# A change to a kernel

A Trainium2 kernel in raw Bass. Each change is traced through the code before it is run; then its result is given, and at the end why.

## The inputs

From the reference program:

~~~python
D_MODEL = 1024
BATCH = 1
SEQ = 512
DEPTH = 2
GRID_W = 64
CTX_LEN = 256
HEAD_DIM = 64
BRANCH_W = 256
N_BRANCH = 4
A_Q_HEADS = 4
A_KV_HEADS = 2
D_Q_HEADS = 4
D_KV_HEADS = 2
FNET_GROUPS = 4
SGU_GROUPS = 4
GROUP_W = 64
CHUNK = 128
Q_BLOCK = 128
WINDOW = 128
ROPE_BASE = 10000.0
EPS = 1e-6
KV_W = 128
IN_SIZES = (BRANCH_W, KV_W, KV_W, BRANCH_W,
            BRANCH_W, KV_W, KV_W, BRANCH_W,
            BRANCH_W, BRANCH_W,
            BRANCH_W, BRANCH_W, BRANCH_W)
IN_W = 9 * BRANCH_W + 4 * KV_W
CHUNK_2 = 64
ROPE_THETA = 10000.0
NORM_EPS = 1e-6
F32 = jnp.float32
SSM_HEAD_DIM = 64
SSM_HEADS = D_MODEL // SSM_HEAD_DIM
SSM_INNER = SSM_HEADS * SSM_HEAD_DIM
SSM_STATE = 128
SSM_GROUPS = 2
CONV_WIDTH = 4
SSM_CONV_CH = SSM_INNER + 2 * SSM_GROUPS * SSM_STATE
DIFF_HEAD_DIM = 64
DIFF_HEADS = D_MODEL // (2 * DIFF_HEAD_DIM)
DIFF_WIDTH = DIFF_HEADS * 2 * DIFF_HEAD_DIM
EVEN_SIZES = (SSM_INNER, SSM_CONV_CH, SSM_HEADS, DIFF_WIDTH, DIFF_WIDTH, DIFF_WIDTH)
def setup_inputs(seed=0):
    out = dict(first_inputs(seed))
    for name, value in second_inputs(seed + 1).items():
        if name != "x":
            out[name + "_2"] = value
    return out
def setup_inputs(seed=0):
    import zlib
    import numpy as np
    out = dict(_drawn_inputs(seed))
    spreads = {}
    factors = {'ctx': 3.239,
     'norm_w': 6.703,
     'qn_a': 8.0,
     'kn_a': 8.0,
     'qn_d': 8.0,
     'kn_d': 8.0,
     'sink_d': 8.0,
     'b_sp': 8.0,
     'b_merge': 8.0,
     'norm_mix_2': 20.873,
     'ev_conv_b_2': 58.688,
     'ev_d_skip_2': 200.0,
     'ev_gate_norm_2': 64.0,
     'ev_subln_2': 64.0,
     'od_lam_re_2': 64.0,
     'od_lam_im_2': 37.272,
     'od_log_step_2': 42.32,
     'od_b_re_2': 54.544,
     'od_b_im_2': 54.12,
     'od_c_re_2': 53.008,
     'od_c_im_2': 54.224,
     'od_d_skip_2': 64.0,
     'od_b_glu_2': 200.0,
     'od_q_norm_2': 200.0,
     'od_kv_norm_2': 200.0,
     'norm_ffn_2': 34.674,
     'norm_final_2': 186.497,
     'ev_lambdas_2': 3.704}
    for name, (base, spread) in spreads.items():
        noise = np.random.default_rng([zlib.crc32(name.encode()), seed]).standard_normal(out[name].shape)
        drawn = base * np.exp(spread * noise) if base else spread * noise
        out[name] = jnp.asarray(drawn.astype(out[name].dtype))
    for name, factor in factors.items():
        out[name] = (out[name] * factor).astype(out[name].dtype)
    return out
~~~

## The kernel

This version passes the check below. Parts that the changes do not touch are left out, as marked.

~~~python
import concourse.bass as bass
from concourse import mybir
from contextlib import ExitStack
import numpy as np
F32 = mybir.dt.float32
I32 = mybir.dt.int32
F32R = mybir.dt.float32r
ACT = mybir.ActivationFunctionType
ALU = mybir.AluOpType
AX = mybir.AxisListType
P = 128
D = 1024
KD = D // P
SEQ = 512
CTX = 256
TOK = SEQ + CTX
XT_TILES = SEQ // P
TILES = TOK // P
DEPTH = 2
PANEL = 256
EPS = 1e-6
NEG = -3.0e38
BANK = 512
# ... lines 24 to 42 left out
        self.at, self.n = {}, 0
# ... lines 44 to 61 left out
def win_jobs(l):
    tiles = TILES if l == 0 else XT_TILES
    jobs = []
    for panel, kind in enumerate(WIN_KINDS):
        if kind in ("q", "z", "u"):
            jobs += [(panel, kind, m, "dve" if kind == "q" else "act") for m in range(2)]
        elif kind == "kv":
            jobs += [(panel, "k", 0, "dve")]
            jobs += [(panel, "vt", t, "dve") for t in range(TILES)]
        else:
            jobs += [(panel, kind, t, "dve" if kind == "f" else "act") for t in range(tiles)]
# ... lines 73 to 81 stand in the diff
    for _h, _k in enumerate(HALVES):
        GEMMS += [(f"up{_n}{_h}", [2] * _k), (f"down{_n}{_h}", [1] * KD)]
    if _n == 0:
        GEMMS += [("od_in", [2, 2, 2, 2, 2]), ("od_low", [4, 4, 12]), ("glu", [4]), ("od_out", [2] * 4)]
WHOLE = ("ada", "od_in", "od_low", "glu", "od_out")
PANEL0, JOB0, DONE, SPLITS, IS_SPLIT = {}, {}, [], [], []
for _name, _counts in GEMMS:
# ... lines 89 to 95 stand in the diff
           "mix1", "odin", "s5w", "s5s", "s5o", "nq", "nkv", "odlow", "mla", "glu", "odout", "ffn1", "up10", "down10", "up11",
           "down11", "final"]
ENDED = {name: n + 1 for n, name in enumerate(STAGES)}
NORMS = [("l0", 8), ("l1", 8), ("mix0", 8), ("gate", 8), ("ffn0", 8), ("mix1", 8), ("q", 3), ("kv", 2),
         ("ffn1", 8), ("final", 8)]
NORM0 = {n: sum(k for _, k in NORMS[:i]) for i, (n, _) in enumerate(NORMS)}
NORMI = {n: i for i, (n, _) in enumerate(NORMS)}
def attention_units(l):
    units = [(b, t, h) for b in range(2) for t in range(XT_TILES) for h in range(4)]
    if l == 0:
        units += [(b, t, h) for b in range(2) for t in range(XT_TILES, TILES) for h in range(4)]
# ... lines 107 to 116 left out
def build(nc, xt, ctxt, cvec, pack1, pack_c, w_fnet, w_ada, w_in, w_br, w_merge, w_out,
          pos, pack2, s5_bc, ev_w_in, ev_w_out, od_w_in, w_glu, w_uq, w_ukv, od_w_out, ffn_gate, ffn_up, ffn_down, out):
    ctx = ExitStack()
    with ctx:
        def sem(name):
            return ctx.enter_context(nc.semaphore(name))
        psum = ctx.enter_context(nc.psum_tensor("psum", [P, 8 * BANK], F32))
        where, placed = [0], [0]
# ... lines 125 to 137 left out
        def take(*shape, at=None):
            if at is None:
                at = where[0]
                where[0] += -(-int(np.prod(shape)) // 16) * 16
            return place(at, shape, F32)
# ... lines 143 to 149 left out
        brs = take(KD, PANEL)
        brs_at = where[0] - KD * PANEL
        sil = take(KD, 2)
        ada = take(DEPTH, 3, KD, 2)
# ... lines 154 to 156 left out
        h_at = where[0]
        h_parts = parts(KD, TOK, at=(h_at, h_at + KD * TOK))
        mrg_parts = parts(KD, TOK, at=(h_at, h_at + KD * TOK))
        where[0] = h_at + 2 * KD * TOK
        gate = take(4, 2, TOK)
        gate_at = where[0] - 8 * TOK
        mrg_at = where[0]
        qk = take(6, TOK)
        vv = take(2, TILES, P)
        mrg = take(KD, TOK, at=mrg_at)
        U = take(2, TOK, at=brs_at)
        otok = take(2, 2 * P, at=brs_at + 2 * TOK)
        gs = take(2, TOK, at=where[0])
# ... lines 170 to 175 stand in the diff
            ap = pk1[:, a:a + n]
            if len(shape) > 1:
# ... lines 178 to 183 left out
        ada_first = [take(KD, PANEL, at=h_at + n * 2048) for n in range(6)] + [take(KD, PANEL, at=gate_at + n * 2048) for n in range(2)]
        sq1, rs1, ts1 = take(2, TOK, at=mrg_at), take(TOK, at=mrg_at + 2 * TOK), take(2, TOK, at=mrg_at + 3 * TOK)
        q_sq, q_rs, t1 = take(3, TOK, at=w_at), take(3 * TOK, at=w_at + 3 * TOK), take(3, TOK, at=w_at + 6 * TOK)
        cs_x, cs_c = take(XT_TILES, 2, SEQ, at=w_at), take(2, 2 * CTX, at=w_at + 7168)
# ... lines 188 to 264 left out
        NORM_AT = {name: (sq1, rs1, ts1) if name in ("l0", "l1") else (sq3, rs3, None) if name in ("q", "kv") else (sq2, rs2, ts2)
                   for name, _ in NORMS}
        u_dram = nc.dram_tensor("u_steps", (SEQ, SEQ), F32, kind="Internal").ap()
        ident, ones = c1("ident"), c1("ones")
        ident2, ones2 = c2("ident"), c2("ones")
        c_loaded = sem("c_loaded")
        x_loaded = sem("x_loaded")
# ... lines 272 to 284 stand in the diff
        silu_ready = sem("silu_ready")
# ... lines 286 to 288 left out
        win_free = {"act": sem("win_free_act"), "dve": sem("win_free_dve")}
# ... lines 290 to 404 left out
        def panel(q):
            return q % 2, 16 * (q // 2 + 1)
        def slot_view(s, k, n):
            return ring[:, s, 0:k * n].rearrange("p (k n) -> p k n", k=k)
        def split_view(q, k, n):
            s = (SPLITS[q] - 1) % 2
            return [w[:, s, 0:k * n].rearrange("p (k n) -> p k n", k=k) for w in w_parts]
# ... lines 412 to 420 stand in the diff
                q0 = PANEL0[stage]
                per = DONE[q0 + 1] - (DONE[q0 - 1] if q0 else 0)
                for s in range(2):
                    free(q0 + s)
                    sp.dma_start(slot_view((q0 + s) % 2, k, n), src(0, s)).then_inc(panel_loaded[(q0 + s) % 2], 16)
                with sp.Fori(1, iters) as i:
                    for s in range(2):
                        if IS_SPLIT[q0]:
                            sp.wait_ge(panel_split, i * 2 + (SPLITS[q0 + s] - 2))
                        else:
                            sp.wait_ge(gemm_done, i * per + (DONE[q0 + s] - per))
                        sp.dma_start(slot_view((q0 + s) % 2, k, n), src(i, s)).then_inc(panel_loaded[(q0 + s) % 2], 16)
            def load_panel(q, dst, src):
                free(q)
                sp.dma_start(dst, src).then_inc(panel_loaded[q % 2], 16)
            def cols_of(w):
                v = w.rearrange("(k p) n -> p k n", p=P)
                return lambda i, s: v[:, :, bass.ds(i * 2 * PANEL + s * PANEL, PANEL)]
            sp.dma_start(xT[:, :, 0:SEQ], xt).then_inc(x_loaded, 16)
            sp.dma_start(xT[:, :, SEQ:TOK], ctxt).then_inc(x_loaded, 16)
# ... lines 441 to 447 stand in the diff
                    for g in range(2):
# ... lines 449 to 478 stand in the diff
                        else:
                            sp.wait_ge(panel_split, i * 4 + (SPLITS[q0 + r] - 2))
                        sp.dma_start(slot_view(s, KD, PANEL), mg_v[:, :, bass.ds(i * PANEL + r * D, PANEL)])\
                            .then_inc(panel_loaded[s], 16)
                merge_turn(0, True)
                with sp.Fori(1, 4) as i:
                    merge_turn(i, False)
                stream(f"wout{l}", cols_of(w_out[l]), KD, PANEL, 2)
            def cols2(w, k0=0):
                v = w.rearrange("(k p) n -> p k n", p=P)
                return lambda i, s: v[:, :, bass.ds(i * 2 * PANEL + s * PANEL, PANEL)]
            after(sp, "merge1")
            sp.dma_start(pk2, pack2).then_inc(pack2_loaded, 16)
            ev_v = ev_w_in[0].rearrange("(k p) n -> p k n", p=P)
            stream("ev_zx", lambda i, s: ev_v[:, :, bass.ds(i * 2 * PANEL + s * PANEL, PANEL)], KD, PANEL, 5)
# ... lines 494 to 526 left out
            sp.wait_ge(final_ready, 8)
            sp.dma_start(out, hT).then_inc(out_stored, 16)
            sp.wait_ge(out_stored, 16)
        @block.tensor
        def _(pe):
            mm = nc.tensor.matmul
            ones_now = [ones]
            def ready(q):
                s, n = panel(q)
                pe.wait_ge(panel_loaded[s], n)
                return s
            def turn_ready(q, i):
                s, n = panel(q)
                pe.wait_ge(panel_loaded[s], i * 16 + n)
                return s
            def split_ready(q, k=KD, n=PANEL, i=None):
                pe.wait_ge(panel_split, SPLITS[q] if i is None else i + SPLITS[q])
                return split_view(q, k, n)
# ... lines 545 to 559 left out
            def ada_job(p, w):
                for m in range(2):
                    o = 7 * BANK + 64 + 4 * p + 2 * m
# ... lines 563 to 568 stand in the diff
                before = {e: sum(1 for j in win_jobs(0) if j[3] == e) if l else 0 for e in freed}
# ... lines 570 to 581 stand in the diff
                        last = product(psum[:, b:b + SEQ], weights, lambda part, k: h_parts[part][:, k, 0:SEQ])
                        if l == 0 or kind == "k":
# ... lines 584 to 587 left out
            def qk_norm(l):
                for b in range(2):
# ... lines 590 to 593 left out
                    for t in range(3):
                        if l == 0 or t == 2:
                            last = mm(psum[:, 3 * BANK + t * CTX:3 * BANK + (t + 1) * CTX], c1("block_ones"),
# ... lines 597 to 603 left out
            def attention(l):
                units = attention_units(l)
                base = UNITS0[l]
                def scores(u):
                    b, t, h = units[u]
                    first, n_x, _ = unit_keys(b, t)
# ... lines 610 to 635 left out
                def mix(u):
                    b, t, h = units[u]
                    blocks = unit_keys(b, t)[2]
# ... lines 639 to 647 stand in the diff
                                  vv[:, b, blk, 64 * (h // 2):64 * (h // 2) + 64], start=j == 0, stop=j == len(blocks) - 1)
                    last.then_inc(mixed, 1)
# ... lines 650 to 658 left out
            def fourier(l):
                for pr in range(2):
                    for c, m in enumerate(("cos_c", "nsin_c")):
# ... lines 662 to 668 stand in the diff
                        for t in range(XT_TILES):
# ... lines 670 to 676 stand in the diff
                    last.then_inc(dft_time, 1)
                pe.wait_ge(fnet_w_copied, l + 1)
                for pr in range(2):
# ... lines 680 to 683 left out
                    if l == 0:
                        for c in range(2):
                            last = mm(psum[:, o + BANK:o + BANK + CTX], wfc[:, pr, c, :], ff[:, pr, c, SEQ:TOK],
                                      start=c == 0, stop=c == 1)
                    last.then_inc(dft_done, 1)
            def spatial(l):
                for pr in range(2):
                    for m in range(TILES if l == 0 else XT_TILES):
# ... lines 692 to 697 left out
            def merge(l):
                q0 = PANEL0[f"merge{l}"]
                width = TOK if l == 0 else SEQ
                def turn(i, first):
                    for r in range(4):
                        w = split_ready(q0 + r, i=i * 4)
                        for m in range(2):
                            n = 2 * r + m
                            if n >= 2 or not first:
                                pe.wait_ge(merge_used, i * 8 + (32 * l + n - 1))
                            o = m * 4 * BANK
                            weights = lambda part, k: w[part][:, k, m * P:(m + 1) * P]
# ... lines 710 to 717 stand in the diff
                                if l == 0:
                                    last = mm(psum[:, o + 3 * BANK:o + 3 * BANK + CTX], lw, gate[:, r, k, SEQ:TOK],
# ... lines 720 to 724 left out
            def wout(l):
                q0 = PANEL0[f"wout{l}"]
                def turn(i, first):
                    for s in range(2):
                        w = split_ready(q0 + s, i=i * 2)
                        for m in range(2):
# ... lines 731 to 733 left out
                            elif n == 0:
# ... lines 735 to 744 left out
            pe.wait_ge(pack_loaded, 16 * 9)
            for l in range(DEPTH):
# ... lines 747 to 756 stand in the diff
                qk_norm(l)
                stage_end("pe", pe)
# ... lines 759 to 764 left out
                merge(l)
# ... lines 766 to 1105 left out
        def _(act):
# ... lines 1107 to 1109 left out
            f(sil, sil, ACT.Silu).then_inc(silu_ready, 1)
            act.wait_ge(x_loaded, 32)
# ... lines 1112 to 1121 left out
            def shift(l):
                for k in range(KD):
                    act.wait_ge(scaled, KD * l + k + 1)
                    for a, (lo, hi) in enumerate(((0, SEQ), (SEQ, TOK))):
                        last = f(h_parts[0][:, k, lo:hi], ts1[:, k % 2, lo:hi], ACT.Identity, bias=ada[:, l, 0, k, a:a + 1])
# ... lines 1127 to 1130 left out
                    f(mrg_parts[0][:, k, 0:width], mrg[:, k, 0:width], ACT.Copy).then_inc(mrg_high, 1)
            def win(l):
# ... lines 1133 to 1139 stand in the diff
                        br = {2: 0, 5: 1, 7: 2, 10: 3}[p]
                        last = f(gate[:, br, m, 0:width], psum[:, b:b + width], ACT.Silu)
                    elif kind == "u":
# ... lines 1143 to 1145 left out
                    last.then_inc(win_free["act"], 1)
# ... lines 1147 to 1206 left out
            def merge(l):
                width = TOK if l == 0 else SEQ
                bm = c1("b_merge", DEPTH, 4, KD)
                def turn(i, first):
                    for r in range(4):
                        for m in range(2):
                            n = 2 * r + m
                            act.wait_ge(gemm_done, i * 8 + (JOB0[f"merge{l}"] + n + 1))
# ... lines 1215 to 1217 left out
                            f(gs[:, m, 0:width], psum[:, o:o + width], ACT.Sigmoid,
                              bias=bm[:, l, r, bass.ds(i * 2 + m, 1)]).then_inc(gate_sig, 1)
# ... lines 1220 to 1240 left out
            def ev_zx():
                for n in range(8):
                    act.wait_ge(gemm_done, JOB0["ev_zx"] + n + 1)
# ... lines 1244 to 1286 left out
            def ev_qkv():
# ... lines 1288 to 1291 left out
                for n in range(16):
                    act.wait_ge(gemm_done, JOB0["ev_qk"] + n + 1)
# ... lines 1294 to 1296 left out
                for n in range(16):
                    act.wait_ge(gemm_done, JOB0["ev_v"] + n + 1)
# ... lines 1299 to 1342 left out
            def ffn_up_(n, h):
                base = KF * n + h * HALVES[0]
                def turn(i, first):
                    for m in range(2):
                        act.wait_ge(gemm_done, i * 4 + (JOB0[f"up{n}{h}"] + m + 1))
# ... lines 1348 to 1350 left out
                    for m in range(2):
                        act.wait_ge(hid_raw, i * 2 + (base + m + 1))
                        f(hid_parts[0][:, bass.ds(i * 2 + m, 1), :].rearrange("p o n -> p (o n)"), th[:, m, :], ACT.Copy).then_inc(hid_high, 1)
# ... lines 1354 to 1361 left out
            def od_in():
# ... lines 1363 to 1372 left out
                for n in range(10):
                    act.wait_ge(gemm_done, JOB0["od_in"] + n + 1)
# ... lines 1375 to 1401 left out
            def od_low():
                for h in range(MLAH):
                    act.wait_ge(gemm_done, JOB0["od_low"] + h + 1)
                    f(qm[0:96, h, :], psum[0:96, (h % 4) * BANK:(h % 4 + 1) * BANK], ACT.Copy).then_inc(qm_raw, 1)
                for n in range(12):
                    act.wait_ge(gemm_done, JOB0["od_low"] + 8 + n + 1)
# ... lines 1408 to 1412 left out
            def glu():
                for m in range(4):
                    act.wait_ge(gemm_done, JOB0["glu"] + m + 1)
# ... lines 1416 to 1426 left out
        @block.vector
# ... lines 1428 to 1438 stand in the diff
                                             op0=ALU.add, op1=ALU.mult))
            def norm(name, width, dim):
# ... lines 1441 to 1446 stand in the diff
                order(v.reciprocal(rs[:, 0:width], rs[:, 0:width]))
# ... lines 1448 to 1454 stand in the diff
                    for a, (lo, hi) in enumerate(((0, SEQ), (SEQ, TOK))):
                        last = v.scalar_tensor_tensor(out=h_parts[1][:, k, lo:hi], in0=ts1[:, k % 2, lo:hi], scalar=ada[:, l, 0, k, a:a + 1],
                                                      in1=h_parts[0][:, k, lo:hi].bitcast(F32), op0=ALU.add, op1=ALU.subtract)
                    return last
                for k in range(KD + 1):
                    if k < KD:
                        for a, (lo, hi) in enumerate(((0, SEQ), (SEQ, TOK))):
# ... lines 1462 to 1467 left out
            def split_merged(l):
                width = TOK if l == 0 else SEQ
                for k in range(KD):
                    dve.wait_ge(mrg_high, KD * l + k + 1)
# ... lines 1472 to 1481 stand in the diff
                    if kind in ("q", "k"):
                        t = 3 * br + (m if kind == "q" else 2)
                        last = v.tensor_copy(qk[:, t, 0:width], psum[:, b:b + width])
                    elif kind == "vt":
                        last = v.tensor_copy(vv[:, br, m, :], psum[:, b + P:b + PANEL])
# ... lines 1487 to 1492 stand in the diff
                rc = q_rs[:, 3 * SEQ:3 * TOK].rearrange("p (t n) -> p t n", t=3)
                t_x = t1[:, 0:3, 0:SEQ]
                for b in range(2):
                    n = 2 * l + b
                    dve.wait_ge(qk_summed, n + 1)
                    lo = 0 if l == 0 else 2 * CTX
                    v.tensor_scalar(q_rs[:, 0:3 * SEQ], psum[:, 0:3 * SEQ], 1.0 / 64, EPS, ALU.mult, ALU.add)
                    v.tensor_scalar(q_rs[:, 3 * SEQ + lo:3 * TOK], psum[:, 3 * SEQ + lo:3 * TOK], 1.0 / 64, EPS,
                                    ALU.mult, ALU.add).then_inc(qk_var, 1)
# ... lines 1502 to 1518 left out
            def attention(l):
                units = attention_units(l)
                base = UNITS0[l]
                def maxes(u):
                    b, t, h = units[u]
                    first, n_x, blocks = unit_keys(b, t)
# ... lines 1525 to 1555 left out
                for u in range(len(units) + 2):
# ... lines 1557 to 1560 left out
                    if u >= 2:
                        outputs(u - 2)
# ... lines 1563 to 1572 stand in the diff
                    dve.wait_ge(dft_done, 2 * l + pr + 1)
                    g = gate[:, 2, pr, 0:width]
                    v.tensor_tensor(g, psum[:, 2 * pr * BANK:2 * pr * BANK + width], g, ALU.mult)
            def spatial(l):
                tiles = TILES if l == 0 else XT_TILES
                for pr in range(2):
# ... lines 1579 to 1582 left out
                    order(v.tensor_tensor(w.rearrange("p (m c) -> p m c", m=tiles),
                                          psum[:, o:o + tiles * P].rearrange("p (m c) -> p m c", m=tiles), b, ALU.add))
# ... lines 1585 to 1587 left out
            def merge(l):
                width = TOK if l == 0 else SEQ
                def turn(i):
                    for r in range(4):
                        for m in range(2):
# ... lines 1593 to 1595 left out
                            acc = mrg[:, bass.ds(i * 2 + m, 1), 0:width].rearrange("p o n -> p (o n)")
                            if r == 0:
                                v.tensor_tensor(acc, gs[:, m, 0:width], y, ALU.mult).then_inc(merge_used, 1)
                            else:
# ... lines 1600 to 1603 left out
                                v.tensor_tensor(acc, acc, tmp[:, m, 0:width], ALU.add).then_inc(merge_added, 1)
                with dve.Fori(0, 4) as i:
                    turn(i)
            def wout(l):
                with dve.Fori(0, 2) as i:
                    for n in range(4):
                        dve.wait_ge(gemm_done, i * 4 + (JOB0[f"wout{l}"] + n + 1))
# ... lines 1611 to 1668 left out
            def ev_zx():
                taps = c2("conv_w", 12, 4)
                for n in range(12):
                    b = ((8 + n) % 6) * BANK
                    dve.wait_ge(gemm_done, JOB0["ev_zx"] + 8 + n + 1)
# ... lines 1674 to 1715 left out
            def ssd_heads():
                tri = c2("tri").unsqueeze(1).broadcast_to([P, NCH, P])
                ch = lambda a: a.rearrange("p (c t) -> p c t", c=NCH)
                def mask(h):
# ... lines 1720 to 1722 left out
                    v.tensor_tensor(ch(tm[:, h % 2, :]), ch(bcs[:, h % 2, :]), tri, ALU.add).then_inc(masked, 1)
# ... lines 1724 to 1742 left out
            def ev_qkv():
                l4 = c2("lambdas", 2, 2, 64)
                order(v.tensor_tensor(lam_products, l4[:, :, 0, :], l4[:, :, 1, :], ALU.mult))
                v.tensor_reduce(lamw[:, 0:2], lam_products, AX.X, ALU.add).then_inc(lam_dot, 1)
# ... lines 1747 to 1752 left out
                for n in range(16):
# ... lines 1754 to 1757 left out
                    v.tensor_tensor(qk2[:, n, :], qk2[:, n, :], swp, ALU.add).then_inc(roped, 1)
# ... lines 1759 to 1803 left out
            def subln():
                r = vd.rearrange("p c n -> p (c n)")
                order(v.tensor_scalar(cols[:, 16:17], c2("subln"), 1.0 - LAM_INIT, None, ALU.mult))
                for h in range(8):
                    dve.wait_ge(sub_summed, h + 1)
                    v.tensor_scalar(r[:, h * SEQ:(h + 1) * SEQ], psum[:, h * BANK:(h + 1) * BANK], 1.0 / P, EPS, ALU.mult, ALU.add).then_inc(sub_var, 1)
# ... lines 1810 to 1819 left out
                for n in range(KD):
                    dve.wait_ge(gemm_done, JOB0["ev_out"] + KD + n + 1)
                    v.tensor_tensor(xT[:, n, 0:SEQ], psum[:, n * BANK:(n + 1) * BANK], xT[:, n, 0:SEQ], ALU.add)
            def residual(stage, per, banks, signal, iters):
                with dve.Fori(0, iters) as i:
                    for n in range(banks):
                        dve.wait_ge(gemm_done, i * per + (JOB0[stage] + n + 1))
                        x = xT[:, bass.ds(i * banks + n, 1), 0:SEQ].rearrange("p o n -> p (o n)")
                        v.tensor_tensor(x, psum[:, n * BANK:(n + 1) * BANK], x, ALU.add).then_inc(signal, 1)
            def ffn_up_(n, h):
                base = KF * n + h * HALVES[0]
                tile = lambda part, i, m: hid_parts[part][:, bass.ds(i * 2 + m, 1), :].rearrange("p o n -> p (o n)")
                def turn(i):
                    for m in range(2):
                        dve.wait_ge(gate_silu, i * 2 + (base + m + 1))
                        dve.wait_ge(gemm_done, i * 4 + (JOB0[f"up{n}{h}"] + 2 + m + 1))
# ... lines 1836 to 1844 left out
            def od_in():
# ... lines 1846 to 1878 left out
                def turn_by(re_out, im_out, re, im, c, s, ns):
                    order(tt(tw[:, 0], re, wide(c), ALU.mult))
                    order(tt(tw[:, 1], im, wide(s), ALU.mult))
                    tt(re_out, tw[:, 0], tw[:, 1], ALU.add).then_inc(dve_order, 1)
                    order.n += 1
                    dve.wait_ge(dve_order, order.n)
# ... lines 1885 to 1928 left out
            def s5_states():
# ... lines 1930 to 1936 left out
                v.tensor_tensor_scan(flat(s_in), flat(r8), flat(zz), 0.0, ALU.mult, ALU.add).then_inc(s5_rot_ready, 1)
# ... lines 1938 to 1942 left out
            def s5_outputs():
                for t in range(4):
                    dve.wait_ge(y_turned, t + 1)
                    v.scalar_tensor_tensor(out=yg[:, t, :], in0=uT[:, t, :], scalar=c2("s5_skip")[:, t:t + 1],
                                           in1=psum[:, (4 + t) * BANK:(5 + t) * BANK], op0=ALU.mult, op1=ALU.add).then_inc(s5_skipped, 1)
            def od_low():
                r = slice(0, 96)
                for h in range(MLAH):
# ... lines 1951 to 1953 left out
                    v.tensor_tensor(qm[r, h, :], qm[r, h, :], swm[r], ALU.add).then_inc(qm_roped, 1)
# ... lines 1955 to 1977 left out
        def _(pool):
            g = nc.gpsimd
            g.memset(wf, 0.0).then_inc(fnet_zeroed, 1)
            g.memset(zero, 0.0).then_inc(zeroed, 1)
            pool.wait_ge(zeroed, 1)
            def split(s, n, raw_slot, loads, number):
                raw, high, low = ring[:, raw_slot, 0:n], w_parts[0][:, s, 0:n], w_parts[1][:, s, 0:n]
                pool.wait_ge(panel_loaded[raw_slot], loads)
                g.tensor_tensor(high, raw, zero.broadcast_to([P, n]), ALU.add).then_inc(panel_high, 1)
                pool.wait_ge(panel_high, number)
                g.tensor_tensor(low, raw, high.bitcast(F32), ALU.subtract).then_inc(panel_split, 1)
            def splits(stage, n, count):
                q0 = PANEL0[stage]
                number = SPLITS[q0]
                per = DONE[q0 + 1] - DONE[q0] if count > 1 else 0
                used = [q for q in range(q0) if IS_SPLIT[q]][-2:]
                for t in range(2):
                    if used:
                        pool.wait_ge(gemm_done, DONE[used[t]])
                    split((number - 1 + t) % 2, n, *panel(q0 + t), number + t)
                even = count - count % 2
                with pool.Fori(1, even // 2) as i:
                    for t in range(2):
                        q = q0 + t
                        pool.wait_ge(gemm_done, i * (2 * per) + (DONE[q] - 2 * per))
                        split((number - 1 + t) % 2, n, q % 2, i * 16 + panel(q)[1], i * 2 + (number + t))
                if count % 2:
                    q = q0 + even
# ... lines 2006 to 2013 stand in the diff
                    split((SPLITS[q] - 1) % 2, KD * PANEL, *panel(q), SPLITS[q])
                after(pool, f"spat{l}")
                splits(f"merge{l}", KD * PANEL, 16)
# ... lines 2017 to 2023 left out
            def ffn(n):
                for h, k_tiles in enumerate(HALVES):
# ... lines 2026 to 2063 left out
def tables1(i):
# ... lines 2065 to 2073 left out
    cs_c = np.stack([c2, s2], 1) / np.sqrt(CTX)
# ... lines 2075 to 2154 left out
def kernel(**inputs):
# ... lines 2156 to 2159 left out
    args = [nc.dram_tensor(f"in_{k}", a.shape, mybir.dt.from_np(a.dtype), kind="ExternalInput").ap() for k, a in arrays.items()]
    args.append(nc.dram_tensor("out_x", (P, KD, SEQ), F32, kind="ExternalOutput").ap())
# ... lines 2162 to 2165 left out
~~~

## The check

Each version is built for the chip and then run in the instruction-level simulator with its race detector on. The run must end, and the outputs must be finite and agree with the reference within bounds. A version can fail by a data race, a semaphore race, a deadlock, NaN or inf, wrong values, a read of memory that it has not written, or a refusal by the build. The simulator fills memory that was never written with NaN and refuses most reads of bytes that still belong to an earlier tile.

## Change 1, to the kernel above

~~~diff
--- before.py
+++ after.py
@@ -73,9 +73,22 @@
     return jobs
 def per_panel(jobs, panels):
     return [sum(1 for j in jobs if j[0] == p) for p in range(panels)]
+ADA_FIRST = 8
+ADA_AFTER = [2] * 7 + [1] * 2 + [0] * 2
+ADA_GROUP = [[ADA_FIRST + sum(ADA_AFTER[:p]) + j for j in range(n)] for p, n in enumerate(ADA_AFTER)]
+ADA_BY_DVE = ADA_FIRST // 2
+def ada_at(n):
+    jobs = win_jobs(0)
+    p = jobs[n][0]
+    odd = [j for j in range(1, len(jobs), 2) if jobs[j][0] == p]
+    return ADA_GROUP[p - 1] if p and n == odd[0] else []
+def ada_column(panel):
+    n = [n for n in range(len(win_jobs(0))) if panel in ada_at(n)][0]
+    return (n % 4) * 2 * BANK + BANK + CTX + 4 * (panel - ADA_FIRST)
 GEMMS = []
 for _l in range(DEPTH):
-    GEMMS += [(f"win{_l}", per_panel(win_jobs(_l), 11))] + [("ada", [1] * 16)] * (_l == 0)
+    for _p, _n in enumerate(per_panel(win_jobs(_l), 11)):
+        GEMMS += [(f"win{_l}.{_p}", [_n])] + [(f"ada.{_p}", [0] * ADA_AFTER[_p])] * (_l == 0)
     GEMMS += [(f"merge{_l}", [2] * 16), (f"wout{_l}", [2] * 4)]
 GEMMS += [("ev_zx", [2] * 10), ("ev_qk", [2] * 8), ("ev_v", [4] * 4), ("ev_out", [2] * 8)]
 for _n in range(2):
@@ -89,7 +102,7 @@
     PANEL0[_name], JOB0[_name] = len(DONE), DONE[-1] if DONE else 0
     for _c in _counts:
         DONE.append((DONE[-1] if DONE else 0) + _c)
-        IS_SPLIT.append(_name not in WHOLE)
+        IS_SPLIT.append(_name.split(".")[0] not in WHOLE)
         SPLITS.append((SPLITS[-1] if SPLITS else 0) + IS_SPLIT[-1])
 STAGES = [f"{s}{_l}" for _l in range(DEPTH) for s in ("norm", "win", "qk", "att", "four", "spat", "merge", "wout")]
 STAGES += ["mix0", "zx", "prep", "states", "heads", "gate", "qkv", "diff", "evout", "ffn0", "up00", "down00", "up01", "down01",
@@ -170,6 +183,7 @@
         tmp = take(2, TOK, at=where[0] + 2 * TOK)
         bf = take(TILES, PANEL)
         cv = take(TILES, PANEL)
+        ada_acc = take(3, 2, PANEL, at=where[0] - TILES * PANEL)
         pk1 = take(PACK1.n)
         def c1(name, *shape):
             a, n = PACK1.at[name]
@@ -272,13 +286,15 @@
         pack_loaded = sem("pack_loaded")
         fnet_zeroed = sem("fnet_zeroed")
         panel_loaded = [sem("panel_loaded0"), sem("panel_loaded1")]
-        br_loaded = sem("br_loaded")
+        br_loaded = [sem(f"br_loaded{r}") for r in range(4)]
         out_stored = sem("out_stored")
         gemm_done = sem("gemm_done")
         done = {e: sem(f"stage_done_{e}") for e in ("pe", "act", "dve")}
-        ada_loaded, ada_first_done, zeroed = sem("ada_loaded"), sem("ada_first_done"), sem("zeroed")
+        ada_loaded = [sem(f"ada_loaded{n}") for n in range(ADA_FIRST // 2)]
+        ada_weighed, ada_summed = sem("ada_weighed"), sem("ada_summed")
+        ada_first_done, zeroed = sem("ada_first_done"), sem("zeroed")
         panel_high, panel_split = sem("panel_high"), sem("panel_split")
-        cs_loaded = sem("cs_loaded")
+        cs_loaded, cs_ctx_loaded = sem("cs_loaded"), sem("cs_ctx_loaded")
         shifted = sem("shifted")
         mrg_high, mrg_split = sem("mrg_high"), sem("mrg_split")
         act_order, dve_order = sem("act_order"), sem("dve_order")
@@ -412,9 +428,12 @@
         @block.sync
         def _(sp):
             sp.dma_start(sil, cvec).then_inc(c_loaded, 16)
+            ada_q = [PANEL0[f"ada.{p}"] + j for p, n in enumerate(ADA_AFTER) for j in range(n)]
             def free(q):
                 if q >= 2 and IS_SPLIT[q - 2]:
                     sp.wait_ge(panel_split, SPLITS[q - 2])
+                elif q - 2 in ada_q:
+                    sp.wait_ge(ada_weighed, ADA_BY_DVE + ada_q.index(q - 2) + 1)
                 elif q >= 2:
                     sp.wait_ge(gemm_done, DONE[q - 2])
             def stream(stage, src, k, n, iters):
@@ -441,7 +460,7 @@
             sp.dma_start(pk1, pack1).then_inc(pack_loaded, 16)
             ada_v = w_ada.rearrange("l (k p) n -> p l k n", p=P)
             for n in range(8):
-                sp.dma_start(ada_first[n], ada_v[:, 0, :, n * PANEL:(n + 1) * PANEL]).then_inc(ada_loaded, 16)
+                sp.dma_start(ada_first[n], ada_v[:, 0, :, n * PANEL:(n + 1) * PANEL]).then_inc(ada_loaded[n // 2], 16)
             sp.wait_ge(fnet_zeroed, 1)
             for l in range(DEPTH):
                 for pr in range(2):
@@ -449,30 +468,34 @@
                         sp.dma_start(wf[64 * g:64 * g + 64, l, pr, 64 * g:64 * g + 64],
                                      w_fnet[l, 2 * pr + g]).then_inc(pack_loaded, 16)
             for l in range(DEPTH):
-                q0 = PANEL0[f"win{l}"]
                 win_v = w_in[l].rearrange("(k p) n -> p k n", p=P)
                 for p in range(11):
-                    load_panel(q0 + p, slot_view((q0 + p) % 2, KD, PANEL), win_v[:, :, p * PANEL:(p + 1) * PANEL])
+                    q = PANEL0[f"win{l}.{p}"]
+                    load_panel(q, slot_view(q % 2, KD, PANEL), win_v[:, :, p * PANEL:(p + 1) * PANEL])
+                    if l == 0:
+                        for j, a in enumerate(ADA_GROUP[p]):
+                            q = PANEL0[f"ada.{p}"] + j
+                            load_panel(q, slot_view(q % 2, KD, PANEL), ada_v[:, a // 12, :, a % 12 * PANEL:(a % 12 + 1) * PANEL])
                 after(sp, f"qk{l}")
                 sp.dma_start(cs_x.rearrange("p t c n -> p (t c n)"), pack_c[:, 0:4096]).then_inc(cs_loaded, 16)
                 if l == 0:
-                    q0 = PANEL0["ada"]
-                    for j in range(16):
-                        load_panel(q0 + j, slot_view((q0 + j) % 2, KD, PANEL),
-                                   ada_v[:, (8 + j) // 12, :, (8 + j) % 12 * PANEL:((8 + j) % 12 + 1) * PANEL])
                     after(sp, "att0")
-                    sp.dma_start(cs_c.rearrange("p t n -> p (t n)"), pack_c[:, 4096:5120]).then_inc(cs_loaded, 16)
+                    sp.dma_start(cs_c.rearrange("p t n -> p (t n)"), pack_c[:, 4096:5120]).then_inc(cs_ctx_loaded, 16)
                 q0 = PANEL0[f"merge{l}"]
                 mg_v = w_merge[l].rearrange("(k p) n -> p k n", p=P)
                 br_v = w_br[l].rearrange("r (k p) n -> p (r k) n", p=P)
                 def merge_turn(i, first):
+                    def br_panel(r):
+                        sp.dma_start(brs[:, 2 * r:2 * r + 2, :], br_v[:, 2 * r:2 * r + 2, bass.ds(i * PANEL, PANEL)])\
+                            .then_inc(br_loaded[r], 16)
                     for r in range(4):
-                        if r == 0 and not first:
-                            sp.wait_ge(gemm_done, i * 8 + JOB0[f"merge{l}"])
-                        elif r == 2 and first:
+                        if not first:
+                            sp.wait_ge(gemm_done, i * 8 + (JOB0[f"merge{l}"] + 2 * r - 6))
+                            br_panel(r)
+                        elif r == 2:
                             after(sp, f"spat{l}")
-                        if r == (2 if first else 0):
-                            sp.dma_start(brs, br_v[:, :, bass.ds(i * PANEL, PANEL)]).then_inc(br_loaded, 16)
+                            for n in range(4):
+                                br_panel(n)
                         s = (q0 + r) % 2
                         if first:
                             free(q0 + r)
@@ -563,6 +586,13 @@
                     for k in range(KD):
                         last = mm(psum[:, o:o + 2], w[:, k, m * P:(m + 1) * P], sil[:, k, :], start=k == 0, stop=k == KD - 1)
                 return last
+            def ada_sum(j, o):
+                pe.wait_ge(ada_weighed, j + 1)
+                for m in range(2):
+                    for a in range(2):
+                        last = mm(psum[:, o + 2 * m + a:o + 2 * m + a + 1], ada_acc[:, j % 3, a, m * P:(m + 1) * P], ones[:, 0:1],
+                                  start=True, stop=True)
+                last.then_inc(ada_summed, 1)
             def win(l):
                 jobs = win_jobs(l)
                 freed = {"act": 0, "dve": 0}
@@ -570,12 +600,15 @@
                 at = -1
                 for n, (p, kind, m, _) in enumerate(jobs):
                     if p != at:
-                        at, w = p, split_ready(PANEL0[f"win{l}"] + p)
+                        at, w = p, split_ready(PANEL0[f"win{l}.{p}"])
                     if n >= 4:
                         e = jobs[n - 4][3]
                         freed[e] += 1
                         pe.wait_ge(win_free[e], before[e] + freed[e])
                     b = (n % 4) * 2 * BANK
+                    if l == 0:
+                        for a in ada_at(n):
+                            ada_sum(ADA_BY_DVE + a - ADA_FIRST, ada_column(a))
                     tile = slice(m * P, (m + 1) * P)
                     if kind in ("q", "z", "u", "k"):
                         weights = lambda part, k: w[part][:, k, tile]
@@ -639,9 +672,6 @@
                     pe.wait_ge(turned_copied, base + l + u + 1)
                     if u >= 2:
                         pe.wait_ge(o_scaled, base + u - 1)
-                    if l == 0 and u % 2 and u < 32:
-                        q = PANEL0["ada"] + u // 2
-                        ada_job(8 + u // 2, slot_view(ready(q), KD, PANEL)).then_inc(gemm_done, 1)
                     o = (6 + u % 2) * BANK
                     for j, blk in enumerate(blocks):
                         last = mm(psum[:, o:o + 64], probT[:, u % 2, j * P:(j + 1) * P],
@@ -662,7 +692,7 @@
                         last = mm(psum[:, 7 * BANK + (2 * pr + c) * P:7 * BANK + (2 * pr + c + 1) * P], c1(m), wf[:, l, pr, :],
                                   start=True, stop=True)
                 last.then_inc(fnet_w, 1)
-                pe.wait_ge(cs_loaded, 16 + 32 * l)
+                pe.wait_ge(cs_loaded, 16 * (l + 1))
                 for pr in range(2):
                     for c in range(2):
                         o = (2 * pr + c) * BANK
@@ -670,7 +700,7 @@
                             last = mm(psum[:, o:o + BANK], bf[:, t, pr * P:(pr + 1) * P], cs_x[:, t, c, :],
                                       start=t == 0, stop=t == XT_TILES - 1)
                     if l == 0:
-                        pe.wait_ge(cs_loaded, 32)
+                        pe.wait_ge(cs_ctx_loaded, 16)
                         for t in range(2):
                             last = mm(psum[:, (4 + pr) * BANK:(5 + pr) * BANK], bf[:, XT_TILES + t, pr * P:(pr + 1) * P],
                                       cs_c[:, t, :], start=t == 0, stop=t == 1)
@@ -710,8 +740,8 @@
                             product(psum[:, o:o + SEQ], weights, lambda part, k: h_parts[part][:, k, 0:SEQ])
                             if l == 0:
                                 product(psum[:, o + SEQ:o + TOK], weights, lambda part, k: h_parts[part][:, k, SEQ:TOK])
-                            if n == 0:
-                                pe.wait_ge(br_loaded, i * 16 + 64 * l + 16)
+                            if m == 0:
+                                pe.wait_ge(br_loaded[r], i * 16 + 64 * l + 16)
                             for k in range(2):
                                 lw = brs[:, 2 * r + k, m * P:(m + 1) * P]
                                 last = mm(psum[:, o + 2 * BANK:o + 3 * BANK], lw, gate[:, r, k, 0:SEQ], start=k == 0, stop=k == 1)
@@ -747,10 +777,13 @@
                 norm(f"l{l}", TOK)
                 if l == 0:
                     pe.wait_ge(silu_ready, 1)
-                    pe.wait_ge(ada_loaded, 16 * 8)
-                    for p in range(8):
-                        last = ada_job(p, ada_first[p])
+                    for n in range(ADA_FIRST // 2):
+                        pe.wait_ge(ada_loaded[n], 32)
+                        last = ada_job(2 * n, ada_first[2 * n])
+                        if n:
+                            ada_sum(n - 1, 7 * BANK + 64 + 4 * (2 * n - 1))
                     last.then_inc(ada_first_done, 1)
+                    ada_sum(ADA_FIRST // 2 - 1, 7 * BANK + 64 + 4 * (ADA_FIRST - 1))
                 stage_end("pe", pe)
                 win(l)
                 stage_end("pe", pe)
@@ -1133,7 +1166,7 @@
                 for n, (p, kind, m, e) in enumerate(win_jobs(l)):
                     if e != "act":
                         continue
-                    act.wait_ge(gemm_done, JOB0[f"win{l}"] + n + 1)
+                    act.wait_ge(gemm_done, JOB0[f"win{l}.0"] + n + 1)
                     b = (n % 4) * 2 * BANK
                     width = TOK if l == 0 else SEQ
                     if kind == "z":
@@ -1428,11 +1461,30 @@
         def _(dve):
             v = nc.vector
             order = Order(dve, dve_order)
-            def modulation(p0, p1):
+            dve.wait_ge(pack_loaded, 16 * 9)
+            dve.wait_ge(x_loaded, 32)
+            def modulation(p0, p1, o):
                 t0, t1_ = 2 * p0, 2 * p1
                 order(v.tensor_tensor(ada.rearrange("p l s k a -> p (l s k) a")[:, t0:t1_, :],
-                                      psum[:, 7 * BANK + 64 + 2 * t0:7 * BANK + 64 + 2 * t1_].rearrange("p (m a) -> p m a", a=2),
+                                      psum[:, o:o + 2 * (t1_ - t0)].rearrange("p (m a) -> p m a", a=2),
                                       c1("b_ada")[:, t0:t1_].unsqueeze(2).broadcast_to([P, t1_ - t0, 2]), ALU.add))
+            def weigh(w, j):
+                if j >= 3:
+                    dve.wait_ge(ada_summed, j - 2)
+                for k in range(KD):
+                    for a in range(2):
+                        acc = ada_acc[:, j % 3, a, :]
+                        if k:
+                            dve.wait_ge(dve_order, order.n - 1)
+                        if k == 0:
+                            last = v.tensor_scalar(acc, w[:, k, :], sil[:, k, a:a + 1], None, ALU.mult)
+                        else:
+                            last = v.scalar_tensor_tensor(out=acc, in0=w[:, k, :], scalar=sil[:, k, a:a + 1], in1=acc, op0=ALU.mult, op1=ALU.add)
+                        if (k, a) == (KD - 1, 1):
+                            last.then_inc(ada_weighed, 1)
+                        else:
+                            last.then_inc(dve_order, 1)
+                            order.n += 1
             def norm_scale(l):
                 order(v.scalar_tensor_tensor(out=asc[:, l], in0=ada[:, l, 1], scalar=1.0,
                                              in1=c1("norm_w", DEPTH, KD)[:, l, :].unsqueeze(2).broadcast_to([P, KD, 2]),
@@ -1441,6 +1493,11 @@
                 b, k_tiles = NORM0[name], dict(NORMS)[name]
                 n = NORMI[name]
                 rs = NORM_AT[name][1]
+                if name == "l0":
+                    dve.wait_ge(silu_ready, 1)
+                    for j in range(ADA_BY_DVE):
+                        dve.wait_ge(ada_loaded[j], 32)
+                        weigh(ada_first[2 * j + 1], j)
                 dve.wait_ge(summed, b + k_tiles)
                 v.tensor_scalar(rs[:, 0:width], psum[:, 0:width], 1.0 / dim, EPS, ALU.mult, ALU.add).then_inc(var_ready, 1)
                 dve.wait_ge(std_ready, n + 1)
@@ -1448,7 +1505,8 @@
             def scale(l):
                 if l == 0:
                     dve.wait_ge(ada_first_done, 1)
-                    modulation(0, 8)
+                    dve.wait_ge(ada_summed, ADA_BY_DVE)
+                    modulation(0, ADA_FIRST, 7 * BANK + 64)
                     norm_scale(0)
                 def low(k):
                     dve.wait_ge(shifted, KD * l + k + 1)
@@ -1472,10 +1530,17 @@
                     v.tensor_tensor(mrg_parts[1][:, k, 0:width], mrg[:, k, 0:width], mrg_parts[0][:, k, 0:width].bitcast(F32),
                                     ALU.subtract).then_inc(mrg_split, 1)
             def win(l):
+                at = -1
                 for n, (p, kind, m, e) in enumerate(win_jobs(l)):
+                    if l == 0 and p != at:
+                        at = p
+                        for j, a in enumerate(ADA_GROUP[p]):
+                            s, loads = panel(PANEL0[f"ada.{p}"] + j)
+                            dve.wait_ge(panel_loaded[s], loads)
+                            weigh(slot_view(s, KD, PANEL), ADA_BY_DVE + a - ADA_FIRST)
                     if e != "dve":
                         continue
-                    dve.wait_ge(gemm_done, JOB0[f"win{l}"] + n + 1)
+                    dve.wait_ge(gemm_done, JOB0[f"win{l}.0"] + n + 1)
                     b = (n % 4) * 2 * BANK
                     width = TOK if l == 0 or kind == "k" else SEQ
                     br = p // 3
@@ -1487,6 +1552,12 @@
                     else:
                         last = v.tensor_copy(bf[:, m, :], psum[:, b:b + PANEL])
                     last.then_inc(win_free["dve"], 1)
+                if l == 0:
+                    dve.wait_ge(win_free["act"], sum(1 for j in win_jobs(0) if j[3] == "act"))
+                    dve.wait_ge(ada_summed, ADA_BY_DVE + sum(ADA_AFTER))
+                    for a in range(ADA_FIRST, ADA_FIRST + sum(ADA_AFTER)):
+                        modulation(a, a + 1, ada_column(a))
+                    norm_scale(1)
             def qk_norm(l):
                 w = c1("qk_w", DEPTH, 6)
                 rx = q_rs[:, 0:3 * SEQ].rearrange("p (t n) -> p t n", t=3)
@@ -1563,10 +1634,6 @@
                         if u - 2 >= 6 and u % 4 == 0:
                             gates((u - 8) // 4, u - 2)
                 gates(len(units) // 4 - 1, len(units))
-                if l == 0:
-                    dve.wait_ge(gemm_done, DONE[PANEL0["ada"] + 15])
-                    modulation(8, 24)
-                    norm_scale(1)
             def fourier(l):
                 width = TOK if l == 0 else SEQ
                 for pr in range(2):
@@ -2006,8 +2073,7 @@
                     pool.wait_ge(gemm_done, DONE[q - 2])
                     split((number - 1) % 2, n, *panel(q), SPLITS[q])
             for l in range(DEPTH):
-                q0 = PANEL0[f"win{l}"]
-                for q in range(q0, q0 + 11):
+                for q in [PANEL0[f"win{l}.{p}"] for p in range(11)]:
                     before = [b for b in range(q) if IS_SPLIT[b]][-2:]
                     if len(before) == 2:
                         pool.wait_ge(gemm_done, DONE[before[0]])
~~~

### Trace

1. The hunks in order.
 - Tables: ADA_FIRST, ADA_AFTER, ADA_GROUP, `ada_at`, `ada_column`; GEMMS alternates `win0.p` with zero-job `ada.p`; IS_SPLIT tests the prefix.
 - `ada_acc`, 3x2x256 words, laid on `cv`.
 - Semaphores: four `br_loaded`, four `ada_loaded`, `ada_weighed`, `ada_summed`, `cs_ctx_loaded`.
 - SP: `free`, the ada loads, the window and branch loads.
 - PE: `ada_sum` in norm and win; ada jobs leave attention; the waits in fourier and merge change.
 - ACT: JOB0 name only.
 - DVE: two start waits, `weigh`, modulation moved to the end of win(0).
 - Pool: panel list.

2. Table arithmetic. ADA_AFTER sums to 14+2 = 16, so panels 8..23. WIN_KINDS is left out; the z map {2,5,7,10}, `br = p // 3` and the input sizes imply q, kv, z, q, kv, z, f, z, u, v, z. That order of u and v is inferred. Job starts are then 0, 2, 9, 11, 13, 20, 22, 28, 30, 32, 38, with 40 jobs. The first odd jobs for p=1..9 are 3, 9, 11, 13, 21, 23, 29, 31, 33. Panel indices: win at 0, 3, 6, 9, 12, 15, 18, 21, 23, 25, 26, and merge0 still at 27. Ada entries add 0 to DONE, so `JOB0["win0.0"] + n + 1` counts as before, and they add nothing to SPLITS.

3. PSUM columns. n=3 gives 3*1024+768 = 3840: bank 7, column 256. n=9 gives 1792+8: bank 3, column 264. Every chosen n is odd, so only banks 3 and 7 are used, at columns 256..319. Do window products overwrite them? A job writes at most b..b+767, whose second bank ends at column 255. A later start=True clears bits of the bank, and the Trainium skill's PSUM page says bits and not data. The sums survive until the read. Each sum is a single start/stop matmul issued before that slot's product, so no open group loses its bits.

4. Can the new PE writes meet a reader? For n>=4 `pe.wait_ge(win_free[e], ...)` for job n-4 precedes `ada_sum`, and that job is the slot's last reader. For n=3 the previous reader of bank 7 is `modulation(0, ADA_FIRST, 7 * BANK + 64)`, in the norm stage. PE reads h in job 0 with no printed wait except `stage_end`; its body is left out, but the correct h of the passing version makes it a cross-engine barrier. Job 0 thus already follows the modulation.

5. Norm stage. PE: n=0 runs ada_job(0); n=1 runs ada_job(2) and ada_sum(0) at 64+4; n=2 runs panel 4 and sum 1 at 64+12; n=3 runs panel 6 and sum 2 at 64+20; sum 3 lands at 64+28. DVE weighs `ada_first[2*j+1]`, panels 1, 3, 5, 7, which matches. `ada_loaded[n // 2]` reaches 32 only when both loads of the pair landed. weigh(3) waits `ada_summed` >= 1, which PE gives after its l0 sums. Could PE's sums need DVE? The printed DVE norm starts at `summed` and makes no squares, so they come from elsewhere, and no cycle forms. `last` still names ada_job(6)'s matmul when `ada_first_done` is attached; the odd columns are covered by `ada_summed` >= 4. `modulation` waits for both.

6. The accumulation chain. (0,0) makes order.n 1, (0,1) 2; (1,0) waits 1, (1,1) waits 2 with n=3. Each step waits for its own accumulator two instructions earlier. The final (7,1) waits 14 and increments `ada_weighed`; (7,0) sits before it in the strict FIFO Vector queue, and engine-attached increments fire on completion. The next weigh starts at n=15, makes 16 and 17, and waits 16: consistent. Operands are fp32 SBUF with a [P,1] scalar, all starting at partition 0, so no quadrant hazard.

7. Value of `ada_sum`: the stationary [128,128] block against `ones[:, 0:1]` sums over partitions into column o+2m+a. That is ada_job's layout, and both operands are fp32. Panel 8+i is `ada_v[:, a // 12, :, a % 12 ...]`; modulation(a, a+1) writes rows 2a, 2a+1 from four columns. The bias applies once.

8. Ring slots. q=1 loads at once, q=2 after split of 0, q=3 after `ada_weighed` >= 5 (index 0: 4+0+1), q=6 after >= 7, q=26 after >= 20 (q-2=24, index 15). DVE weighs q=1 in slot 1 at count 16, then q=2 in slot 0 at count 32; q=24 is slot 0, count 208. A slot's next load always waits for its consumer, so a count cannot be met by a different load.

9. Deadlock in win(0)? At p=0, j=4,5 need ada_summed 2 and 3, already 4. At p=1, j=7 needs 5: sum 4 at PE n=3, which needs q=3 split, and q=3 was released by j=4. PE n=4 needs job 0 freed, which DVE does before the p=1 weighing. At p=2, j=9 needs 7: sum 6 at n=9, needing q=6 (released by weighing q=4 at p=1) and job 5 freed. At p=5, j=15 needs 13: sum 12 at n=21, needing q=15 (q=13 weighed at p=4) and job 17, which DVE already copied. At p=6, j=17 needs 15, sum 14 at n=23, needing job 19 and q=18. Last, j=19 at p=8 needs 17: sum 16 at n=29, with job 25 freed. Each wait looks backwards, so the loop advances.

10. `ada_acc` on `cv`. Slot reuse waits j-2 sums, i.e. sum j-3. But ACT writes v tiles into `cv` during panel 9, jobs 32..37. Does that hit live sums? Slot 0 is cv[0:2], last used by j=18, summed at n=31 before job 32. Slot 2 is last used by j=17, summed at n=29. Slot 1 is cv[2:4], used by j=19, summed at n=33, while cv[2] is written only after job 34. PE issues and completes in order, so `gemm_done` carries each order. Under the inferred u-then-v order this is clean; v before u would break it. `sq1` and `ts1` end below bf, and `tmp` on the same bytes is for merge.

11. End of win(0): DVE waits all ACT frees, hence job 39, and 20 sums, so PE and ACT are off banks 3 and 7 when it reads. The removed attention wait had only that modulation as its consumer; norm_scale(1) now comes earlier.

12. Merge loads. For turn i, branch r, `gemm_done` >= 8i+JOB0+2r-6 equals jobs 2r and 2r+1 of turn i-1 finished, exactly the readers of brs[2r:2r+2]. At i=1, r=3 this is JOB0+8, and turn 0's panels are already issued, so PE can get there. PE waits `br_loaded[r]` >= 16i+64l+16: 16 at first, 64 last in layer 0, 80 first in layer 1. First loads follow `after(sp, "spat")`, guarding U. DFT: `cs_loaded` is 16 then 32, and the context half has its own semaphore.

13. Pool's list skips ada panels, and `before` filters by IS_SPLIT; for q=6 it is [0,3], waiting DONE[0]=2. Nine more semaphores; the total is left out. No SBUF growth.

14. Weighing: no fault followed from any printed line. The riskiest access is `ada_acc` sharing `cv` with the v tiles; the placement of sum 19 at n=33, before job 34, closes it, given u before v. The remaining doubt lies in WIN_KINDS and the unprinted helpers. The forecast is a pass.

Verdict before the run: it passes the check (chance of passing: 86 in 100).

### Result

The version passed the check.

## Why change 1 passed

A near version failed with a semaphore race:

~~~text
SemaphoreRace: PE (I-3104) waits for semaphore $125 cs_loaded >= 16, which can be met by SP (I-128) (incremented it to 16) and also by SP (I-132) (incremented it to 32): on hardware the wait may pass after either.
~~~

From that version to this one:

~~~diff
--- before.py
+++ after.py
@@ -295,5 +295,5 @@
         ada_first_done, zeroed = sem("ada_first_done"), sem("zeroed")
         panel_high, panel_split = sem("panel_high"), sem("panel_split")
-        cs_loaded = sem("cs_loaded")
+        cs_loaded, cs_ctx_loaded = sem("cs_loaded"), sem("cs_ctx_loaded")
         shifted = sem("shifted")
         mrg_high, mrg_split = sem("mrg_high"), sem("mrg_split")
@@ -481,5 +481,5 @@
                 if l == 0:
                     after(sp, "att0")
-                    sp.dma_start(cs_c.rearrange("p t n -> p (t n)"), pack_c[:, 4096:5120]).then_inc(cs_loaded, 16)
+                    sp.dma_start(cs_c.rearrange("p t n -> p (t n)"), pack_c[:, 4096:5120]).then_inc(cs_ctx_loaded, 16)
                 q0 = PANEL0[f"merge{l}"]
                 mg_v = w_merge[l].rearrange("(k p) n -> p k n", p=P)
@@ -693,5 +693,5 @@
                                   start=True, stop=True)
                 last.then_inc(fnet_w, 1)
-                pe.wait_ge(cs_loaded, 16 + 32 * l)
+                pe.wait_ge(cs_loaded, 16 * (l + 1))
                 for pr in range(2):
                     for c in range(2):
@@ -701,5 +701,5 @@
                                       start=t == 0, stop=t == XT_TILES - 1)
                     if l == 0:
-                        pe.wait_ge(cs_loaded, 32)
+                        pe.wait_ge(cs_ctx_loaded, 16)
                         for t in range(2):
                             last = mm(psum[:, (4 + pr) * BANK:(5 + pr) * BANK], bf[:, XT_TILES + t, pr * P:(pr + 1) * P],
~~~

The version holds most narrowly at the DFT table loads. The `cs_x` and `cs_c` copies are issued with no wait on the first one's completion between them; `after(sp, "att0")` waits for a compute stage. The near version counted both on `cs_loaded`. Its message says PE's wait `cs_loaded >= 16` can be met by SP (I-128), which raised it to 16, and by SP (I-132), which raised it to 32. In the order in which SP issues the copies that count on `cs_loaded`, these are the `cs_x` and `cs_c` loads of layer 0.

The rule stands in the message and in the Trainium skill's DMA page: completion is not FIFO per issuing engine, and engine completions of two DMAs sharing a semaphore can fill one count before the first has landed.

Here `cs_c` increments `cs_ctx_loaded`, and PE waits `16 * (l + 1)` on `cs_loaded`. Layer 1's load follows `after(sp, "qk1")`, past layer 0's wait.

The kernel before the change shared the semaphore and passed. Likely its ada panels protected it in the checker: SP issued them after `cs_x`, and PE waited on their `panel_loaded` in attention. Moving them into the window stage removed that. That pass settles nothing about the chip.

The trace in hindsight. The forecast was right. Step 12 reached the deciding place, "`cs_loaded` is 16 then 32, and the context half has its own semaphore", but never asked what a shared count would allow, nor linked the split to the removed attention panels. Steps 2, 9 and 10 rested on the left-out `WIN_KINDS`, inferred as u before v; steps 4 and 5 rested on the unprinted `stage_end` and norm helpers. The pass settles for the simulator that no deadlock, race on `ada_acc` over `cv`, or wrong modulation value arises. Recounted, sum 19 falls at n=33, before job 34's tile is written to `cv[2]`, the first tile under slot 1, and the semaphores grow by nine.

To carry over. When a change moves loads or their waits elsewhere, check every semaphore shared by two DMAs around the old place: if the second's increment is ordered neither after the wait for the first count nor after the first's increments, that wait may be met by either, and one cure, as here, is its own semaphore.
